# Issue order on the sync queue: scheduled loads against weight prefetch and spill stores

A Trainium2 kernel in raw Bass, reviewed for correctness before it was run.

## The reference

~~~python
import jax, jax.numpy as jnp
from jax import lax
import numpy as np
import math
D_MODEL = 2048
BATCH = 1
SEQ = 256
DEPTH = 1
N_DN_HEADS = 8
DN_HEAD_DIM = 128
DN_WIDTH = N_DN_HEADS * DN_HEAD_DIM
N_FOURIER_GROUPS = 8
FOURIER_GROUP_DIM = 128
FOURIER_WIDTH = N_FOURIER_GROUPS * FOURIER_GROUP_DIM
CONV_WIDTH = 5
CHUNK = 64
D_FF = 4 * D_MODEL
N_BRANCHES = 2
EPS = 1e-6
SPLIT_SIZES = (DN_WIDTH, DN_WIDTH, DN_WIDTH, DN_WIDTH, FOURIER_WIDTH, 4 * N_DN_HEADS, N_BRANCHES * D_MODEL)
IN_WIDTH = int(sum(SPLIT_SIZES))
SPLIT_POINTS = tuple(int(s) for s in np.cumsum(SPLIT_SIZES)[:-1])
def rms_norm(x, g):
    xf = x.astype(jnp.float32)
    y = xf * lax.rsqrt(jnp.mean(xf * xf, axis=-1, keepdims=True) + EPS)
    return (y * g.astype(jnp.float32)).astype(x.dtype)
def l2_norm(x):
    return x * lax.rsqrt(jnp.sum(x * x, axis=-1, keepdims=True) + EPS)
def centred_short_conv(u, w):
    c = u.shape[-1]
    pad = (CONV_WIDTH - 1) // 2
    return lax.conv_general_dilated(u, w[:, None, :].astype(u.dtype), window_strides=(1,),
                                    padding=[(pad, pad)], dimension_numbers=("NWC", "WIO", "NWC"),
                                    feature_group_count=c)
def gated_delta_rule_chunked(q, k, v, g, beta):
    b, h, t, dk = q.shape
    dv = v.shape[-1]
    n = t // CHUNK
    q = q.reshape(b, h, n, CHUNK, dk)
    k = k.reshape(b, h, n, CHUNK, dk)
    v = v.reshape(b, h, n, CHUNK, dv)
    gc = jnp.cumsum(g.reshape(b, h, n, CHUNK), axis=-1)
    beta = beta.reshape(b, h, n, CHUNK, 1)
    idx = jnp.arange(CHUNK)
    incl = idx[:, None] >= idx[None, :]
    strict = idx[:, None] > idx[None, :]
    diff = gc[..., :, None] - gc[..., None, :]
    decay = jnp.where(incl, jnp.exp(jnp.where(incl, diff, 0.0)), 0.0)
    kb = k * beta
    m = jnp.where(strict, jnp.einsum("bhnid,bhnjd->bhnij", kb, k) * decay, 0.0)
    a_mat = m + jnp.eye(CHUNK, dtype=m.dtype)
    rhs = jnp.concatenate([v * beta, kb * jnp.exp(gc)[..., None]], axis=-1)
    sol = lax.linalg.triangular_solve(a_mat, rhs, left_side=True, lower=True, unit_diagonal=True)
    u, w = sol[..., :dv], sol[..., dv:]
    qk = jnp.where(incl, jnp.einsum("bhnid,bhnjd->bhnij", q, k) * decay, 0.0)
    q_dec = q * jnp.exp(gc)[..., None]
    k_dec = k * jnp.exp(gc[..., -1:] - gc)[..., None]
    g_last = jnp.exp(gc[..., -1])
    xs = tuple(jnp.moveaxis(a, 2, 0) for a in (q_dec, k_dec, u, w, qk, g_last))
    def step(s, inp):
        qd, kd, uc, wc, qkc, gl = inp
        v_new = uc - jnp.einsum("bhck,bhkv->bhcv", wc, s)
        o = jnp.einsum("bhck,bhkv->bhcv", qd, s) + jnp.einsum("bhij,bhjv->bhiv", qkc, v_new)
        s = s * gl[..., None, None] + jnp.einsum("bhck,bhcv->bhkv", kd, v_new)
        return s, o
    s0 = jnp.zeros((b, h, dk, dv), jnp.float32)
    _, o = lax.scan(step, s0, xs)
    return jnp.moveaxis(o, 0, 2).reshape(b, h, t, dv)
def gated_deltanet_branch(q, k, v, z, scal, conv_w, a_log_f, a_log_b, dt_b_f, dt_b_b, g_head, w_up):
    b, t, _ = q.shape
    dtype = q.dtype
    qkv = jax.nn.silu(centred_short_conv(jnp.concatenate([q, k, v], axis=-1), conv_w)).astype(jnp.float32)
    q, k, v = jnp.split(qkv, 3, axis=-1)
    heads = lambda a: a.reshape(b, t, N_DN_HEADS, DN_HEAD_DIM).transpose(0, 2, 1, 3)
    q = l2_norm(heads(q)) * (DN_HEAD_DIM ** -0.5)
    k = l2_norm(heads(k))
    v = heads(v)
    scal = scal.astype(jnp.float32).transpose(0, 2, 1)
    beta_f, beta_b, a_f, a_b = jnp.split(scal, 4, axis=1)
    beta_f, beta_b = jax.nn.sigmoid(beta_f), jax.nn.sigmoid(beta_b)
    g_f = -jnp.exp(a_log_f.astype(jnp.float32))[:, None] * jax.nn.softplus(a_f + dt_b_f.astype(jnp.float32)[:, None])
    g_b = -jnp.exp(a_log_b.astype(jnp.float32))[:, None] * jax.nn.softplus(a_b + dt_b_b.astype(jnp.float32)[:, None])
    o_f = gated_delta_rule_chunked(q, k, v, g_f, beta_f)
    flip = lambda a: jnp.flip(a, axis=2)
    o_b = flip(gated_delta_rule_chunked(flip(q), flip(k), flip(v), flip(g_b), flip(beta_b)))
    o = (o_f + o_b).transpose(0, 2, 1, 3)
    o = o * lax.rsqrt(jnp.mean(o * o, axis=-1, keepdims=True) + EPS) * g_head.astype(jnp.float32)
    o = o * jax.nn.silu(z.astype(jnp.float32).reshape(b, t, N_DN_HEADS, DN_HEAD_DIM))
    return o.reshape(b, t, DN_WIDTH).astype(dtype) @ w_up
def fourier_branch(f, w_lin):
    b, t, _ = f.shape
    fg = f.astype(jnp.float32).reshape(b, t, N_FOURIER_GROUPS, FOURIER_GROUP_DIM)
    fr = jnp.real(jnp.fft.fft2(fg, axes=(1, 3), norm="ortho"))
    return fr.reshape(b, t, FOURIER_WIDTH).astype(f.dtype) @ w_lin
def first_inputs(seed: int = 0) -> dict:
    key = jax.random.key(seed)
    ks = jax.random.split(key, 20)
    nrm = lambda k, shape, fan_in: jax.random.normal(k, shape, jnp.float32) * (fan_in ** -0.5)
    gain = lambda k, shape: 1.0 + 0.02 * jax.random.normal(k, shape, jnp.float32)
    a_log = lambda k: jnp.log(jax.random.uniform(k, (DEPTH, N_DN_HEADS), jnp.float32, 1.0, 16.0))
    def dt_bias(k):
        dt = jnp.exp(jax.random.uniform(k, (DEPTH, N_DN_HEADS), jnp.float32, np.log(1e-3), np.log(1e-1)))
        return dt + jnp.log(-jnp.expm1(-dt))
    return {
        "x": jax.random.normal(ks[0], (BATCH, SEQ, D_MODEL), jnp.float32),
        "g_mix": gain(ks[1], (DEPTH, D_MODEL)),
        "w_in": nrm(ks[2], (DEPTH, D_MODEL, IN_WIDTH), D_MODEL),
        "conv_w": nrm(ks[3], (DEPTH, CONV_WIDTH, 3 * DN_WIDTH), CONV_WIDTH),
        "a_log_fwd": a_log(ks[4]),
        "a_log_bwd": a_log(ks[5]),
        "dt_bias_fwd": dt_bias(ks[6]),
        "dt_bias_bwd": dt_bias(ks[7]),
        "g_dn_head": gain(ks[8], (DEPTH, DN_HEAD_DIM)),
        "w_dn_up": nrm(ks[9], (DEPTH, DN_WIDTH, D_MODEL), DN_WIDTH),
        "w_fourier": nrm(ks[10], (DEPTH, FOURIER_WIDTH, D_MODEL), FOURIER_WIDTH),
        "w_o": nrm(ks[11], (DEPTH, D_MODEL, D_MODEL), D_MODEL),
        "g_mlp": gain(ks[12], (DEPTH, D_MODEL)),
        "w_mlp_up": nrm(ks[13], (DEPTH, D_MODEL, D_FF), D_MODEL),
        "w_mlp_down": nrm(ks[14], (DEPTH, D_FF, D_MODEL), D_FF),
        "g_final": gain(ks[15], (D_MODEL,)),
    }
def first_block(x, g_mix, w_in, conv_w, a_log_fwd, a_log_bwd, dt_bias_fwd, dt_bias_bwd, g_dn_head,
              w_dn_up, w_fourier, w_o, g_mlp, w_mlp_up, w_mlp_down, g_final):
    for l in range(DEPTH):
        h = rms_norm(x, g_mix[l])
        proj = h @ w_in[l]
        q, k, v, z, f, scal, gates = jnp.split(proj, SPLIT_POINTS, axis=-1)
        y_a = gated_deltanet_branch(q, k, v, z, scal, conv_w[l], a_log_fwd[l], a_log_bwd[l],
                                    dt_bias_fwd[l], dt_bias_bwd[l], g_dn_head[l], w_dn_up[l])
        y_f = fourier_branch(f, w_fourier[l])
        gate_a, gate_f = jnp.split(jax.nn.sigmoid(gates), N_BRANCHES, axis=-1)
        x = x + (gate_a * y_a + gate_f * y_f) @ w_o[l]
        h = rms_norm(x, g_mlp[l])
        x = x + jnp.square(jax.nn.relu(h @ w_mlp_up[l])) @ w_mlp_down[l]
    return rms_norm(x, g_final)
N_MEM = 256
BRANCH_W = 1024
N_BRANCH = 3
CHUNK_2 = 128
SG_GROUPS = 8
SG_GROUP_W = BRANCH_W // SG_GROUPS
SSM_GROUP_W = 16
SSM_GROUPS = BRANCH_W // SSM_GROUP_W
SSM_STATE = 64
XA_HEADS = 4
XA_HEAD_DIM = BRANCH_W // XA_HEADS
N_IN = 7 * BRANCH_W + N_BRANCH * D_MODEL
DT_MIN = 1e-3
DT_MAX = 1e-1
EIG_CLIP = 1e-4
def rms_norm_2(x, g):
    xf = x.astype(jnp.float32)
    y = xf * lax.rsqrt(jnp.mean(xf * xf, axis=-1, keepdims=True) + EPS)
    return (y * g.astype(jnp.float32)).astype(x.dtype)
def layer_norm(x, g, b):
    xf = x.astype(jnp.float32)
    mu = jnp.mean(xf, axis=-1, keepdims=True)
    xc = xf - mu
    y = xc * lax.rsqrt(jnp.mean(xc * xc, axis=-1, keepdims=True) + EPS)
    return (y * g.astype(jnp.float32) + b.astype(jnp.float32)).astype(x.dtype)
def spatial_gating(u, v, ln_g, ln_b, w_s, b_s):
    bsz, seq, _ = v.shape
    n_chunks = seq // CHUNK_2
    vn = layer_norm(v, ln_g, ln_b).reshape(bsz, n_chunks, CHUNK_2, SG_GROUPS, SG_GROUP_W)
    causal = jnp.tril(jnp.ones((CHUNK_2, CHUNK_2), dtype=bool))
    w = jnp.where(causal[None], w_s, 0).astype(vn.dtype)
    z = jnp.einsum('gts,bcsgd->bctgd', w, vn) + b_s.T[None, None, :, :, None].astype(vn.dtype)
    return u * z.reshape(bsz, seq, BRANCH_W)
def s5_branch(u, a_re, a_im, log_dt, b_re, b_im, c_re, c_im, d, glu_w, glu_b):
    bsz, seq, _ = u.shape
    f32 = jnp.float32
    uf = u.astype(f32).reshape(bsz, seq, SSM_GROUPS, SSM_GROUP_W)
    lam = lax.complex(jnp.minimum(a_re.astype(f32), -EIG_CLIP), a_im.astype(f32))
    dt = jnp.exp(log_dt.astype(f32))[:, None]
    lam_bar = jnp.exp(lam * dt)
    b_mat = lax.complex(b_re.astype(f32), b_im.astype(f32))
    b_bar = ((lam_bar - 1) / lam)[:, :, None] * b_mat
    c_mat = lax.complex(c_re.astype(f32), c_im.astype(f32))
    bu = jnp.einsum('bsgh,gph->bsgp', uf.astype(jnp.complex64), b_bar)
    a_el = jnp.broadcast_to(lam_bar, bu.shape)
    def combine(left, right):
        a_l, s_l = left
        a_r, s_r = right
        return a_r * a_l, a_r * s_l + s_r
    _, states = lax.associative_scan(combine, (a_el, bu), axis=1)
    y = jnp.einsum('bsgp,ghp->bsgh', states, c_mat).real + d.astype(f32) * uf
    y = jax.nn.gelu(y.reshape(bsz, seq, BRANCH_W)).astype(u.dtype)
    return y * jax.nn.sigmoid(y @ glu_w + glu_b)
def memory_cross_attention(q, mem_n, w_k, w_v):
    bsz, seq, _ = q.shape
    n_mem = mem_n.shape[1]
    qh = q.reshape(bsz, seq, XA_HEADS, XA_HEAD_DIM)
    k = (mem_n @ w_k).reshape(bsz, n_mem, XA_HEADS, XA_HEAD_DIM)
    v = (mem_n @ w_v).reshape(bsz, n_mem, XA_HEADS, XA_HEAD_DIM)
    scores = jnp.einsum('bshd,bmhd->bhsm', qh, k).astype(jnp.float32) * (XA_HEAD_DIM ** -0.5)
    p = jax.nn.softmax(scores, axis=-1).astype(v.dtype)
    o = jnp.einsum('bhsm,bmhd->bshd', p, v)
    return o.reshape(bsz, seq, BRANCH_W)
def hybrid_layer(x, mem, pre_g, post_g, mem_g, w_in, sg_ln_g, sg_ln_b, sg_w, sg_b,
                 a_re, a_im, log_dt, b_re, b_im, c_re, c_im, d, glu_w, glu_b,
                 xa_wk, xa_wv, w_branch, w_out):
    bsz, seq, _ = x.shape
    h = rms_norm_2(x, pre_g)
    proj = h @ w_in
    splits = [BRANCH_W * i for i in range(1, 8)]
    a_u, a_v, a_g, b_x, b_g, x_q, x_g, gate_logits = jnp.split(proj, splits, axis=-1)
    y_a = spatial_gating(a_u, a_v, sg_ln_g, sg_ln_b, sg_w, sg_b) * jax.nn.silu(a_g)
    y_b = s5_branch(b_x, a_re, a_im, log_dt, b_re, b_im, c_re, c_im, d, glu_w, glu_b) * jax.nn.silu(b_g)
    y_x = memory_cross_attention(x_q, rms_norm_2(mem, mem_g), xa_wk, xa_wv) * jax.nn.silu(x_g)
    ys = jnp.stack([y_a, y_b, y_x], axis=2)
    branch = jnp.einsum('bsnc,ncd->bsnd', ys, w_branch)
    gates = jax.nn.sigmoid(gate_logits.reshape(bsz, seq, N_BRANCH, D_MODEL))
    merged = jnp.sum(gates * branch, axis=2)
    out = merged @ w_out
    return x + rms_norm_2(out, post_g)
def second_inputs(seed: int = 0) -> dict:
    key = jax.random.key(seed)
    ks = jax.random.split(key, 26)
    f32 = jnp.float32
    def nrm(k, shape, scale):
        return jax.random.normal(k, shape, f32) * scale
    L, D, W = DEPTH, D_MODEL, BRANCH_W
    G, H, P = SSM_GROUPS, SSM_GROUP_W, SSM_STATE
    x = nrm(ks[0], (BATCH, SEQ, D), 1.0)
    mem = nrm(ks[1], (BATCH, N_MEM, D), 1.0)
    pre_norm_g = 1.0 + nrm(ks[2], (L, D), 0.05)
    post_norm_g = 1.0 + nrm(ks[3], (L, D), 0.05)
    mem_norm_g = 1.0 + nrm(ks[4], (L, D), 0.05)
    w_in = nrm(ks[5], (L, D, N_IN), D ** -0.5)
    sg_ln_g = 1.0 + nrm(ks[6], (L, W), 0.05)
    sg_ln_b = nrm(ks[7], (L, W), 0.01)
    sg_w = nrm(ks[8], (L, SG_GROUPS, CHUNK_2, CHUNK_2), 0.5 * CHUNK_2 ** -0.5)
    sg_b = 1.0 + nrm(ks[9], (L, SG_GROUPS, CHUNK_2), 0.1)
    ssm_a_re = -0.5 + nrm(ks[10], (L, G, P), 0.01)
    ssm_a_im = jnp.broadcast_to(math.pi * jnp.arange(P, dtype=f32), (L, G, P))
    ssm_log_dt = jax.random.uniform(ks[11], (L, G), f32, math.log(DT_MIN), math.log(DT_MAX))
    ssm_b_re = nrm(ks[12], (L, G, P, H), (2 * H) ** -0.5)
    ssm_b_im = nrm(ks[13], (L, G, P, H), (2 * H) ** -0.5)
    ssm_c_re = nrm(ks[14], (L, G, H, P), P ** -0.5)
    ssm_c_im = nrm(ks[15], (L, G, H, P), P ** -0.5)
    ssm_d = nrm(ks[16], (L, G, H), 0.5)
    glu_w = nrm(ks[17], (L, W, W), W ** -0.5)
    glu_b = nrm(ks[18], (L, W), 0.01)
    xa_wk = nrm(ks[19], (L, D, W), D ** -0.5)
    xa_wv = nrm(ks[20], (L, D, W), D ** -0.5)
    w_branch = nrm(ks[21], (L, N_BRANCH, W, D), W ** -0.5)
    w_out = nrm(ks[22], (L, D, D), D ** -0.5)
    return {'x': x, 'mem': mem, 'pre_norm_g': pre_norm_g, 'post_norm_g': post_norm_g,
            'mem_norm_g': mem_norm_g, 'w_in': w_in, 'sg_ln_g': sg_ln_g, 'sg_ln_b': sg_ln_b,
            'sg_w': sg_w, 'sg_b': sg_b, 'ssm_a_re': ssm_a_re, 'ssm_a_im': ssm_a_im,
            'ssm_log_dt': ssm_log_dt, 'ssm_b_re': ssm_b_re, 'ssm_b_im': ssm_b_im,
            'ssm_c_re': ssm_c_re, 'ssm_c_im': ssm_c_im, 'ssm_d': ssm_d, 'glu_w': glu_w,
            'glu_b': glu_b, 'xa_wk': xa_wk, 'xa_wv': xa_wv, 'w_branch': w_branch, 'w_out': w_out}
def second_block(x, mem, pre_norm_g, post_norm_g, mem_norm_g, w_in, sg_ln_g, sg_ln_b, sg_w, sg_b,
              ssm_a_re, ssm_a_im, ssm_log_dt, ssm_b_re, ssm_b_im, ssm_c_re, ssm_c_im, ssm_d,
              glu_w, glu_b, xa_wk, xa_wv, w_branch, w_out):
    for l in range(DEPTH):
        x = hybrid_layer(x, mem, pre_norm_g[l], post_norm_g[l], mem_norm_g[l], w_in[l],
                         sg_ln_g[l], sg_ln_b[l], sg_w[l], sg_b[l],
                         ssm_a_re[l], ssm_a_im[l], ssm_log_dt[l], ssm_b_re[l], ssm_b_im[l],
                         ssm_c_re[l], ssm_c_im[l], ssm_d[l], glu_w[l], glu_b[l],
                         xa_wk[l], xa_wv[l], w_branch[l], w_out[l])
    return x
def setup_inputs(seed=0):
    out = dict(first_inputs(seed))
    for name, value in second_inputs(seed + 1).items():
        if name != "x":
            out[name + "_2"] = value
    return out
def reference(
    x, g_mix, w_in, conv_w, a_log_fwd, a_log_bwd, dt_bias_fwd, dt_bias_bwd, g_dn_head, w_dn_up,
    w_fourier, w_o, g_mlp, w_mlp_up, w_mlp_down, g_final, mem_2, pre_norm_g_2, post_norm_g_2,
    mem_norm_g_2, w_in_2, sg_ln_g_2, sg_ln_b_2, sg_w_2, sg_b_2, ssm_a_re_2, ssm_a_im_2,
    ssm_log_dt_2, ssm_b_re_2, ssm_b_im_2, ssm_c_re_2, ssm_c_im_2, ssm_d_2, glu_w_2, glu_b_2,
    xa_wk_2, xa_wv_2, w_branch_2, w_out_2,
):
    x = first_block(
        x, g_mix, w_in, conv_w, a_log_fwd, a_log_bwd, dt_bias_fwd, dt_bias_bwd, g_dn_head,
        w_dn_up, w_fourier, w_o, g_mlp, w_mlp_up, w_mlp_down, g_final,
    )
    return second_block(
        x, mem_2, pre_norm_g_2, post_norm_g_2, mem_norm_g_2, w_in_2, sg_ln_g_2, sg_ln_b_2,
        sg_w_2, sg_b_2, ssm_a_re_2, ssm_a_im_2, ssm_log_dt_2, ssm_b_re_2, ssm_b_im_2,
        ssm_c_re_2, ssm_c_im_2, ssm_d_2, glu_w_2, glu_b_2, xa_wk_2, xa_wv_2, w_branch_2,
        w_out_2,
    )
_drawn_inputs = setup_inputs
def setup_inputs(seed=0):
    import zlib
    import numpy as np
    out = dict(_drawn_inputs(seed))
    spreads = {}
    factors = {'g_mix': 3.306,
     'g_dn_head': 6.559,
     'mem_norm_g_2': 8.0,
     'sg_ln_g_2': 30.955,
     'sg_ln_b_2': 200.0,
     'ssm_a_re_2': 64.0,
     'ssm_a_im_2': 24.024,
     'ssm_log_dt_2': 27.656,
     'ssm_b_re_2': 33.912,
     'ssm_b_im_2': 34.272,
     'ssm_c_re_2': 32.52,
     'ssm_c_im_2': 34.688,
     'glu_w_2': 25.193,
     'glu_b_2': 200.0,
     'g_mlp': 8.0,
     'sg_b_2': 5.139,
     'ssm_d_2': 3.3}
    for name, (base, spread) in spreads.items():
        noise = np.random.default_rng([zlib.crc32(name.encode()), seed]).standard_normal(out[name].shape)
        drawn = base * np.exp(spread * noise) if base else spread * noise
        out[name] = __import__('jax').numpy.asarray(drawn.astype(out[name].dtype))
    for name, factor in factors.items():
        out[name] = (out[name] * factor).astype(out[name].dtype)
    return out
~~~

## The kernel before

This version passed the check below.

Parts that the change does not touch are left out, as marked.

~~~python
from contextlib import ExitStack
import numpy as np
import concourse.bass as bass
from concourse import mybir
F32 = mybir.dt.float32
F32R = mybir.dt.float32r
ALU = mybir.AluOpType
ACT = mybir.ActivationFunctionType
AX = mybir.AxisListType
P = 128
T = 256
NT = T // P
D = 2048
KD = D // P
W = 1024
KW = W // P
HD = 128
NW = 512
KU = 4
UE = KU * NW
RAW = 4
HIGH = 4
AHEAD = 3
EPS = 1e-6
NPIECE = 8
LEVELS = (1, 2, 4, 8, 16, 32)
MAGIC = 12582912.0
TWO_PI = (6.28125, 0.0019340515136718750, 1.2556659146e-06)
# ... lines 29 to 59 left out
CHUNKS = weight_chunks()
INDEX = {(c[0], c[1]): i for i, c in enumerate(CHUNKS)}
FIRST = list(np.cumsum([0] + [c[2] for c in CHUNKS]))
FIRST = [int(f) for f in FIRST]
UNITS = FIRST[-1]
EMPTIED = [sum(1 for c in CHUNKS[:i + 1] if c[3] == by) * NT for i in range(len(CHUNKS))
# ... lines 66 to 70 left out
SPILLED = {"w_z": ACT.Silu, "w_gate_f": ACT.Sigmoid, "w_gate_a": ACT.Sigmoid,
# ... lines 72 to 75 left out
SPILLS = [i for i, c in enumerate(CHUNKS) if c[0] in SPILLED]
SPILL_OF = {i: k for k, i in enumerate(SPILLS)}
SMALL = [("ident", 128), ("g_mix", 16), ("ones", 128), ("LE", 128), ("GE", 128), ("GT", 128), ("LT", 128), ("causal", 128),
# ... lines 79 to 86 left out
NSMALL = _n
# ... lines 88 to 114 left out
SSM_STRIDE = 3
def schedule():
# ... lines 117 to 125 left out
    for half in (0, 1):
# ... lines 127 to 131 left out
        at = end("w_v", half)
        steps = delta_steps(half)
        places = 2 * ((end("w_q", 1) - 4 if half == 0 else end("w_gate_a", 3) - 1) - at) - 1
        for i, step in enumerate(steps):
            put_at(2 * at + 1 + i * places // len(steps), *step)
    put(end("w_gate_a", 3) - 1, "load_z")
    for k in range(8):
# ... lines 139 to 218 left out
SCHED = schedule()
LOOP0 = FIRST[INDEX[("w_mlp_up", 2)]]
LOOP_UNITS = 32
LOOPS = 3
# ... lines 223 to 242 left out
KB = 1024
def build(nc, t_in, out, old, new):
    with ExitStack() as ctx:
        sem = lambda n: ctx.enter_context(nc.semaphore(n))
        base = -(-nc.sbuf_base // 64) * 64
        ctx.enter_context(nc.sbuf_tensor("arena", [P, 52984], F32))
# ... lines 249 to 350 left out
        acc = ctx.enter_context(nc.psum_tensor("acc", [P, 2, NT, NW], F32))
        banks = ctx.enter_context(nc.psum_tensor("banks", [P, 4, NW], F32))
        spilled = nc.dram_tensor("spilled", [len(SPILLS), NT, P, NW], F32).ap()
# ... lines 354 to 379 left out
        BANK_OF = old["bank"] if old else {}
# ... lines 381 to 385 left out
        RG, EM, EB, MM = (lambda d: wb[d]), (lambda d: wb[2 + d]), (lambda d: wb[4 + d]), (lambda d: wb[6 + d])
        QK, MT = (lambda d: wb[8 + d]), (lambda d: wb[10 + d])
# ... lines 388 to 397 left out
        RMS = {"x": 80, "mlp": 82, "pre": 84, "mem": 86, "final": 88, "out": 90}
        rms = lambda tag, t: st_[:, RMS[tag] + t:RMS[tag] + t + 1]
        pre_gain = st_[:, 124:140]
        A_FREE = {"heads": end("w_gate_a", 3), "mlp": end("w_dn_up", 3), "pre": end("w_mlp_up", 2 * NPIECE - 1)}
        JOBS = {
# ... lines 403 to 419 left out
                 wide(cols["mem_g"][:, kt:kt + 4], P)) for kt in range(0, KD, 4)]
        for p in range(NPIECE):
            for j in range(2):
                JOBS[f"hidden{p}.{j}"] = [
                    (rows_src(hidden, t, 4 * j), b_dst(KW * (p % 2) + 4 * j, t), "square", None)
                    for t in range(NT)]
        def operand(name):
            if name in ("w_o", "w_out"):
                return lambda k: (b_hi[k // KW][:, k % KW, :], b_lo[k // KW][:, k % KW, :])
            if name in ("w_fourier", "w_branch0"):
                return lambda k: (b_hi[0][:, k, :], b_lo[0][:, k, :])
            if name in ("glu_w",):
                return lambda k: (b_hi[1][:, k, :], b_lo[1][:, k, :])
            if name.startswith("w_mlp_down"):
                i = int(name[10:]) % 2
                return lambda k: (b_hi[i][:, k, :], b_lo[i][:, k, :])
            if name.startswith("xa_w"):
                return lambda k: (m_hi[:, k, :], m_lo[:, k, :])
            first = KW if name == "w_branch1" else 0
            return lambda k: (a_hi[:, first + k, :], a_lo[:, first + k, :])
        spill = lambda name, n: spilled[SPILL_OF[INDEX[(name, n)]]].rearrange("t p n -> p t n")
        spills_until = lambda name, n, t: 16 * ((NT * SPILL_OF[INDEX[(name, n)]] + t) // RAW + 1)
        block = ctx.enter_context(nc.Block())
        def value(me, static, per):
            return static if me.it is None else static + me.it * per
        def drive(me, slot_work, after_loop):
            n = 0
            while n < UNITS:
                if n == LOOP0:
                    start = me.count
                    me.per = {k: v for k, v in (old or {}).get("per", {}).items()} if old else \
                        {"act": 0, "dve": 0, "pe": 0, "pool": 0}
                    with me.eng.Fori(0, LOOPS) as it:
                        me.it = it
                        for m in range(LOOP_UNITS):
                            slot_work(n + m)
                    me.it = None
                    per = me.count - start
                    new.setdefault("per", {})[me.key] = per
                    me.count += per * (LOOPS - 1)
                    for j in range(2):
                        for key, x in (("act", "hi"), ("dve", "lo")):
                            if me.key == key:
                                new[f"hidden{NPIECE - 2}.{j}.{x}"] = (key, me.count)
                                for k in range(NT):
                                    new[f"hidden{NPIECE - 2}.{j}.{k}.{x}"] = (key, me.count)
                    after_loop()
                    n += LOOPS * LOOP_UNITS
                    continue
                slot_work(n)
                n += 1
        def run_steps(me, steps, place):
            if 2 * LOOP0 <= place < 2 * (LOOP0 + LOOP_UNITS):
                local = (place - 2 * LOOP0 - 1) / 2
                for s, piece, j in ((4, 1, 0), (8, 1, 1), (20, 2, 0), (24, 2, 1)):
                    if local == s:
                        steps["hidden"](piece, j)
                return
            for step in SCHED.get(place, []):
                if step[0] in steps:
                    steps[step[0]](*step[1:])
        CHUNK_END = {FIRST[i + 1] - 1: i for i in range(len(CHUNKS))}
        CHUNK_AT = {}
        for i in range(len(CHUNKS)):
            for u in range(CHUNKS[i][2]):
                CHUNK_AT[FIRST[i] + u] = i
        @block.sync
        def _(sp):
            me = Side("sp", sp, done, old, new)
            def weight(n, it=None):
                if n >= RAW:
                    value = n - RAW + 1
                    sp.wait_ge(pe_used, value if it is None else value + it * LOOP_UNITS)
                if it is None:
                    src = t_in["w"][n]
                else:
                    src = t_in["w"][bass.ds(n + it * LOOP_UNITS, 1)].rearrange("a p n -> (a p) n")
                sp.dma_start(raw[:, n % RAW, :], src).then_inc(landed[n % RAW], 16)
            def load(dst, src, landing):
                sp.dma_start(dst, src).then_inc(landing, 16)
            def load_spilled(dst, matrix, n, landing):
                for t in range(NT):
                    k = (NT * SPILL_OF[INDEX[(matrix, n)]] + t) % RAW
                    sp.wait_ge(spill_stored[k], spills_until(matrix, n, t))
                sp.dma_start(dst, spill(matrix, n)).then_inc(landing, 16)
            def load_rows(dst, matrix, landing):
                for n in range(2):
                    load_spilled(dst[:, :, n * NW:(n + 1) * NW], matrix, n, landing)
            def load_z():
                sp.wait_ge(pe_done, me.at("scan1.3.out.PE"))
                sp.wait_ge(dve_done, me.at("scan1.3.out.DVE"))
                load_rows(z_rows[:, :, :, :].rearrange("p t h c -> p t (h c)"), "w_z", loaded["z"])
            def load_gate(k):
                m = "w_gate_f" if k < 4 else "w_gate_a"
                if k < 2:
                    for n in (2, 3):
                        for t in range(NT):
                            sp.wait_ge(spill_stored[(2 * n + t) % RAW], spills_until("w_gate_a", n, t))
                elif k < 6:
                    sp.wait_ge(dve_emptied, emptied(INDEX[("w_fourier", k - 2)], "dve"))
                else:
                    sp.wait_ge(dve_done, me.at(f"w_dn_up{k - 6}.y"))
                load_spilled(gate_in[:, k % 2], m, k % 4, loaded[f"gate{k % 2}"])
            def load_x():
                sp.wait_ge(act_done, me.at("heads.hi"))
                sp.wait_ge(dve_done, me.at("heads.lo"))
                load(x_rows[:, :, :], t_in["x"].rearrange("t p n -> p t n"), loaded["x2"])
            def load_mem(t):
                if t == 0:
                    sp.wait_ge(pe_done, me.at("y.T"))
                else:
                    sp.wait_ge(pe_done, me.at("mem0.T"))
                    sp.wait_ge(dve_done, me.at("mem0.inv"))
                load(mem_rows[:, :], t_in["mem"][t], loaded["mem"])
            def load_g_final():
                sp.wait_ge(pe_used, end(f"w_mlp_down{NPIECE - 2}", 3))
                load(gain[:, :], t_in["g_final"], loaded["g_final"])
            def load_c():
                sp.wait_ge(pe_done, me.at("pre.T"))
                load(c_in[:, 0], t_in["c_re"], loaded["c"])
                load(c_in[:, 1], t_in["c_im"], loaded["c"])
            def load_u():
                sp.wait_ge(pe_done, me.at("pre.T"))
                load_rows(u_rows, "w2_bx", loaded["u"])
            def load_b_pad(ct):
                if ct >= 2:
                    sp.wait_ge(pe_done, me.at(f"ssm{2 * ct - 3}.bu"))
                else:
                    for t in range(NT):
                        sp.wait_ge(spill_stored[2 + t], spills_until("xa_wk", 1, t))
                load(b_pad[:, ct % 2], t_in["b_pad"][ct], loaded[f"b_pad{ct % 2}"])
            def load_gating():
                sp.wait_ge(pe_done, me.at("ssm16.y"))
                sp.wait_ge(dve_done, me.at("ssm15.DVE"))
                sp.wait_ge(pool_done, me.at("ssm15.POOL"))
                load_rows(av, "w2_av", loaded["av"])
                load_rows(au, "w2_au", loaded["au"])
                load_rows(ag, "w2_ag", loaded["ag"])
                load(ln_gb[:, :, :], t_in["ln_gb"], loaded["ln_gb"])
                load(w_sg[:, :, :], t_in["w_sg"], loaded["w_sg"])
            def load_memory():
                sp.wait_ge(act_done, me.at("sg.hi"))
                sp.wait_ge(dve_done, me.at("sg.lo"))
                load_rows(km_rows, "xa_wk", loaded["km"])
                load_rows(vm, "xa_wv", loaded["vm"])
            def load_xq():
                sp.wait_ge(pe_done, me.at("km.T"))
                load_rows(xq_rows, "w2_xq", loaded["xq"])
            def load_xg():
                sp.wait_ge(act_done, me.at("xa3.out"))
                sp.wait_ge(pe_done, me.at("xa3.score"))
                load_rows(xg_rows, "w2_xg", loaded["xg"])
                load(glu_b[:, :], t_in["glu_b"], loaded["glu_b"])
            def load_gate2(k):
                j, n = (0, 2, 1)[k // 4], k % 4
                if k < 2:
                    for c in (2, 3):
                        for t in range(NT):
                            sp.wait_ge(spill_stored[(2 * c + t) % RAW], spills_until("w2_gate2", c, t))
                elif k < 6:
                    sp.wait_ge(dve_emptied, emptied(INDEX[("w_branch0", k - 2)], "dve"))
                else:
                    sp.wait_ge(dve_done, me.at(f"w_branch{(0, 2, 1)[(k - 2) // 4]}{(k - 2) % 4}.y"))
                load_spilled(gate_in[:, k % 2], f"w2_gate{j}", n, loaded[f"gate{k % 2}"])
            def load_bg():
                sp.wait_ge(pe_done, me.at("gelu_rows.T"))
                load_rows(bg_rows, "w2_bg", loaded["bg"])
            def load_post_g():
                sp.wait_ge(pe_done, me.at("glu.T"))
                load(post_gain[:, :], t_in["post_g"], loaded["post_g"])
            def store(i):
                k = SPILL_OF[i]
                for t in range(NT):
                    sp.wait_ge(act_emptied, emptied(i, "act") - NT + t + 1)
                    b = (NT * k + t) % RAW
                    src = stage_b if CHUNKS[i][0].startswith("xa_w") else stage
                    sp.dma_start(spilled[k, t], src[:, b, :]).then_inc(spill_stored[b], 16)
            steps = {"load_z": load_z, "load_gate": load_gate, "load_x": load_x, "load_mem": load_mem,
                     "load_g_final": load_g_final, "load_c": load_c, "load_u": load_u,
                     "load_b_pad": load_b_pad, "load_gating": load_gating, "load_memory": load_memory,
                     "load_xq": load_xq, "load_xg": load_xg, "load_gate2": load_gate2,
                     "load_bg": load_bg, "load_post_g": load_post_g}
            for n in range(KU):
                load(x_rows[:, :, n * NW:(n + 1) * NW],
                     t_in["x"].rearrange("t p n -> p t n")[:, :, n * NW:(n + 1) * NW], loaded[f"x_{n}"])
                if n == 0:
                    load(small[:, 0:P + KD], t_in["small"][:, 0:P + KD], loaded["small"])
                weight(n)
            load(small[:, P + KD:], t_in["small"][:, P + KD:], loaded["rest"])
            load(w_sc[:, :], t_in["w_sc"], loaded["w_sc"])
            load(dft[:, :], t_in["dft"], loaded["dft"])
            load(level_in[:, :], t_in["level"], loaded["level"])
            ends = {FIRST[i + 1] - 1: i for i in SPILLS}
            n = 0
            while n < UNITS:
                if n == LOOP0:
                    with sp.Fori(0, LOOPS) as it:
                        for m in range(LOOP_UNITS):
                            weight(n + m + RAW, it)
                    n += LOOPS * LOOP_UNITS
                    continue
                if n + RAW < UNITS:
                    weight(n + RAW)
                if n in ends:
                    store(ends[n])
                run_steps(me, steps, 2 * n)
                run_steps(me, steps, 2 * n + 1)
                n += 1
            for t in range(NT):
                for h in range(2):
                    sp.wait_ge(dve_done, me.at(f"out{t}{h}"))
                    sp.dma_start(out[0, t * P:(t + 1) * P, h * W:(h + 1) * W], y_rows[:, t, h * W:(h + 1) * W])\
                        .then_inc(out_stored, 16)
            sp.wait_ge(out_stored, 16 * 2 * NT)
        @block.scalar
        def _(act):
            me = Side("act", act, done, old, new)
            ts_user = [None, None]
            ts_turn = [0]
            def split(n):
                act.wait_ge(landed[n % RAW], value(me, 16 * (n // RAW + 1), 16 * LOOP_UNITS // RAW))
                if n >= HIGH:
                    act.wait_ge(pe_used, value(me, n - HIGH + 1, LOOP_UNITS))
                act.activation(w_hi[:, n % HIGH, :], raw[:, n % RAW, :], ACT.Copy)\
                   .then_inc(hi_split, 1)
            def job(tag, j):
                src, dst, mode, g = JOBS[tag][j]
                if mode == "plain":
                    act.wait_ge(pe_done, me.at(f"{tag}.{j}.T"))
                    act.activation(dst[0], four(bank_of(tag, j)), ACT.Copy)\
                        .then_inc(act_done, me.done(f"{tag}.{j}.hi", f"{tag}.hi"))
                    return
                k = ts_turn[0] % 2
                ts_turn[0] += 1
                if mode == "square":
                    if ts_user[k] and me.it is None:
                        act.wait_ge(dve_done, me.at(f"{ts_user[k]}.lo"))
                    act.wait_ge(pe_done, me.at(f"{tag}.{j}.T"))
                    act.activation(ts[:, k, :], bank_of(tag, j), ACT.Square)\
                        .then_inc(act_done, me.done(f"{tag}.{j}.tmp"))
                    act.wait_ge(act_done, me.here())
                else:
                    act.wait_ge(dve_done, me.at(f"{tag}.{j}.tmp"))
                act.activation(dst[0], four(ts[:, k, :]), ACT.Copy)\
                    .then_inc(act_done, me.done(f"{tag}.{j}.hi", f"{tag}.hi"))
                ts_user[k] = f"{tag}.{j}"
            def jobs(tag):
                for j in range(len(JOBS[tag])):
                    job(tag, j)
            def rows_in(tag, n):
                if tag in A_FREE:
                    act.wait_ge(pe_used, A_FREE[tag])
                job(tag, 2 * n)
                job(tag, 2 * n + 1)
            def heads_in(j):
                act.wait_ge(pe_used, A_FREE["heads"])
                job("heads", j)
            def root(tag, c, n):
                act.wait_ge(dve_done, me.at(tag + ".inv"))
                act.activation(st_[:, c:c + n], st_[:, c:c + n], ACT.Sqrt)\
                    .then_inc(act_done, me.done(tag + ".rinv"))
            def empty(i):
                name, n, _, by = CHUNKS[i]
                if by != "act":
                    return
                act.wait_ge(pe_used, value(me, FIRST[i + 1], LOOP_UNITS))
                norm = "x" if i <= INDEX[("w_gate_a", 3)] else "mlp" if name == "w_mlp_up" else \
                    "mem" if name.startswith("xa_w") else "pre"
                if n == 0 and me.it is None:
                    ready = {"w_f": "x.rinv", "w_mlp_up": "mlp.rinv", "xa_wv": "mem1.rinv"}.get(name)
                    if ready:
                        act.wait_ge(act_done, me.at(ready))
                    elif name == "w2_bx":
                        act.wait_ge(dve_done, me.at("pre.scale"))
                for t in range(NT):
                    src, func = acc[:, i % 2, t, :], ACT.Copy
                    if name == "w_f":
                        dst = f_rows[:, t, n * NW:(n + 1) * NW]
                    elif name in ("w_q", "w_k", "w_v"):
                        dst = qkv[:, ("w_q", "w_k", "w_v").index(name), t, :]
                        if n == 1 and name == "w_q" and t == 0:
                            act.wait_ge(pe_done, me.at("scan0.3.out.PE"))
                            act.wait_ge(dve_done, me.at("scan0.3.out.DVE"))
                    elif name == "w_mlp_up":
                        dst, func = hidden[:, t, (n % 2) * NW:(n % 2 + 1) * NW], ACT.Relu
                    else:
                        k, func = NT * SPILL_OF[i] + t, SPILLED[name]
                        dst = (stage_b if name.startswith("xa_w") else stage)[:, k % RAW, :]
                        if k >= RAW:
                            act.wait_ge(spill_stored[k % RAW], 16 * (k // RAW))
                    act.activation(dst, src, func, scale=rms(norm, t)).then_inc(act_emptied, 1)
            def tables():
                act.wait_ge(loaded["rest"], 16)
                act.wait_ge(loaded["w_sc"], 16)
                act.activation(flat(w_sc_hi[:, :, :]), w_sc[:, :], ACT.Copy).then_inc(act_done, me.done("w_sc.hi"))
                act.wait_ge(loaded["level"], 16)
                act.activation(levels[:, :], level_in[:, :], ACT.Copy).then_inc(act_done, me.done("levels"))
            def xo_in(j):
                act.wait_ge(pe_used, end("w2_gate2", 3))
                job("xo", j)
            def scalars(part):
                if part == 0:
                    act.wait_ge(pe_done, me.at("scT.proj"))
                    act.activation(scT[0:32, :], bank_of("scT", 0)[0:32, 0:T], ACT.Copy)\
                        .then_inc(act_done, me.done("scT"))
                if part == 1:
                    act.wait_ge(pe_done, me.at("sc.proj"))
                    b = bank_of("sc", 0)
                    act.wait_ge(act_done, me.at("x.rinv"))
                    for t in range(NT):
                        act.activation(beta[:, 16 * t:16 * t + 16], b[:, 32 * t:32 * t + 16], ACT.Sigmoid, scale=rms("x", t))\
                            .then_inc(act_done, me.done("beta"))
                if part == 2:
                    act.wait_ge(dve_done, me.at("sc.xa"))
                    act.activation(tmp_a, xa, ACT.Abs).then_inc(act_done, me.done())
                    act.wait_ge(act_done, me.here())
                    act.activation(tmp_a, tmp_a, ACT.Exp, scale=-1.0).then_inc(act_done, me.done("sc.exp"))
                    act.activation(e_alog, cols["a_log"], ACT.Exp).then_inc(act_done, me.done("sc.ealog"))
                if part == 3:
                    act.wait_ge(dve_done, me.at("sc.plus1"))
                    act.activation(tmp_b, tmp_a, ACT.Ln).then_inc(act_done, me.done("sc.ln"))
            def decays():
                act.wait_ge(pe_done, me.at("sc.sums"))
                act.activation(e_sc, bank_of("dec", 0)[:, 0:128], ACT.Exp).then_inc(act_done, me.done("e_sc"))
            def fourier(g):
                if g >= 1:
                    act.wait_ge(pe_done, me.at(f"fourier{g}.out"))
                    act.activation(b_hi[0][:, g - 1, :], bank_of("f_out", g)[:, 0:T], ACT.Copy)\
                        .then_inc(act_done, me.done(f"fourier{g}.hi"))
                if g < 8:
                    act.wait_ge(pe_done, me.at(f"fourier{g}.time"))
                    act.activation(fp[:, g % 2, :], bank_of("f_time", g), ACT.Copy)\
                        .then_inc(act_done, me.done(f"fourier{g}.P"))
            def conv_in(half, x, part):
                for b in range(2 if part == 0 else 0):
                    act.wait_ge(pe_done, me.at(f"conv{half}{x}.T{b}"))
                    act.wait_ge(pool_done, me.at(f"pad{half}"))
                    if (half, x) != (0, 0):
                        act.wait_ge(dve_done, me.at(f"conv{half}{x - 1}.sum" if x else f"conv{half - 1}2.sum"))
                    act.activation(padT[:, 2 * b:2 * b + 2, 2:2 + T], bank_of(f"conv{half}{x}",
                        b).rearrange("p (h c) -> p h c", h=2), ACT.Copy)\
                        .then_inc(act_done, me.done(f"conv{half}{x}.pad{b}"))
                if part == 0:
                    return
                act.wait_ge(dve_done, me.at(f"conv{half}{x}.sum"))
                act.activation(flat(convT[:, :, :]), flat(convT[:, :, :]), ACT.Silu)\
                    .then_inc(act_done, me.done(f"conv{half}{x}.silu"))
                if x < 2:
                    act.wait_ge(act_done, me.here())
                    act.activation(flat(squares[:, :, :]), flat(convT[:, :, :]), ACT.Square)\
                        .then_inc(act_done, me.done(f"conv{half}{x}.sq"))
            def conv_norm(half, x):
                act.wait_ge(dve_done, me.at(f"conv{half}{x}.inv"))
                act.activation(flat(squares[:, :, :]), flat(squares[:, :, :]), ACT.Sqrt,
                    scale=1.0 / HD if x == 0 else 1.0)\
                    .then_inc(act_done, me.done(f"conv{half}{x}.rinv"))
            def conv_back(half, x):
                for t in range(NT):
                    act.wait_ge(pe_done, me.at(f"v{half}.T{t}"))
                    act.activation(v_rows[:, t].rearrange("p h c -> p (h c)"), bank_of(f"v{half}", t), ACT.Copy)\
                        .then_inc(act_done, me.done(f"v{half}.rows{t}"))
            def decay(half, t):
                for d in range(2):
                    act.wait_ge(pe_done, me.at(f"decay{half}{t}.D{d}"))
                    if (half, t) != (0, 0):
                        act.wait_ge(pool_done, me.at(f"solT{prev(half, t)}.{d}"))
                    if (half, t) == (1, 0):
                        act.wait_ge(dve_done, me.at("scan0.3.out.DVE"))
                    act.activation(EM(d), bank_of(f"decay{half}{t}", d), ACT.Exp)\
                        .then_inc(act_done, me.done(f"decay{half}{t}.E{d}"))
            def turn(half, t):
                for d in range(2):
                    act.wait_ge(pe_done, me.at(f"turn{half}{t}.M{d}"))
                    act.activation(MT(d), bank_of(f"turnM{half}{t}", d), ACT.Copy)\
                        .then_inc(act_done, me.done(f"turn{half}{t}.MT{d}"))
                for d in range(2):
                    act.wait_ge(pe_done, me.at(f"turn{half}{t}.Q{d}"))
                    act.activation(qkT[:, t, d].rearrange("p h c -> p (h c)"), bank_of(f"turnQ{half}{t}", d),
                        ACT.Copy)\
                        .then_inc(act_done, me.done(f"turn{half}{t}.QT{d}"))
            def solve_y(half, t, n):
                for d in range(2):
                    act.wait_ge(pe_done, me.at(f"solve{half}{t}{n}.Y{d}"))
                    if n == 1:
                        act.wait_ge(dve_done, me.at(f"turn{half}{t}.X{d}"))
                    act.activation(MM(d), bank_of(f"solveY{half}{t}{n}", d), ACT.Copy)\
                        .then_inc(act_done, me.done(f"solve{half}{t}{n}.Yc{d}"))
            def scan_new(half, st):
                for d in range(2):
                    c, t, rs = chunk_of(st, d)
                    act.wait_ge(pe_done, me.at(f"scan{half}.{st}.new{d}"))
                    act.activation(EB(d)[rs, :], bank_of(f"scanN{half}{st}", d)[rs, :], ACT.Copy)\
                        .then_inc(act_done, me.done(f"scan{half}.{st}.vnew{d}"))
            def ssm_small(part):
                T_ = lambda i: ssm_t[:, i, :]
                if part == 0:
                    act.wait_ge(act_done, me.at("pre.hi"))
                    act.activation(T_(0), cols["log_dt"], ACT.Exp).then_inc(act_done, me.done("ssm.dt"))
                if part == 1:
                    act.wait_ge(dve_done, me.at("ssm.ab"))
                    act.activation(T_(4), T_(1), ACT.Exp).then_inc(act_done, me.done())
                    act.activation(T_(5), T_(1), ACT.Tanh, scale=0.5).then_inc(act_done, me.done())
                    act.activation(T_(6), T_(3), ACT.Sin).then_inc(act_done, me.done())
                    act.activation(T_(7), T_(3), ACT.Sin, scale=0.5).then_inc(act_done, me.done("ssm.sin"))
            def ssm_u():
                for j in range(4):
                    t, q = j // 2, j % 2
                    act.wait_ge(pe_done, me.at(f"uT.{j}.T"))
                    act.activation(uT[:, 4 * q:4 * q + 4, t * P:(t + 1) * P], four(bank_of("uT", j)), ACT.Copy)\
# ... lines 829 to 863 left out
            def glu_rest():
                act.wait_ge(dve_emptied, emptied(INDEX[("glu_w", 1)], "dve"))
                act.activation(flat(glu[:, :, :]), flat(glu[:, :, :]), ACT.Sigmoid)\
                    .then_inc(act_done, me.done("glu.sig"))
            steps = {"tables": tables, "scalars": scalars, "decays": decays, "fourier": fourier, "conv_in": conv_in, "conv_norm": conv_norm,
                     "conv_back": conv_back, "decay": decay, "turn": turn, "solve_y": solve_y,
                     "scan_new": scan_new, "heads_norm": lambda part: root("heads", 64, 16) if part == 1 else None,
# ... lines 871 to 889 left out
            def slot_work(n):
                run_steps(me, steps, 2 * n)
                if n + AHEAD < UNITS:
                    split(n + AHEAD)
                if n in CHUNK_END:
                    empty(CHUNK_END[n])
                run_steps(me, steps, 2 * n + 1)
            def after_loop():
                ts_user[:] = [f"hidden{NPIECE - 2}.1.0"] * 2
# ... lines 899 to 901 left out
        def _(pool):
# ... lines 903 to 1008 left out
            def ssm_small(part):
# ... lines 1010 to 1017 left out
                pool.memset(c_pad[:, :, :, :], 0.0).then_inc(pool_done, me.done("cpad.zero"))
            steps = {"conv_in": lambda half, x, part: pads(half) if (x, part) == (0, 0) else None,
                     "key_rows": key_rows, "gram": gram, "decay": decay, "turn": turn, "solve_x": solve_x,
                     "scan_new": scan_new, "ssm": ssm, "sg_norm": sg_norm, "ssm_small": ssm_small}
            for n in range(UNITS):
                if not LOOP0 <= n < LOOP0 + LOOP_UNITS:
                    run_steps(me, steps, 2 * n)
                    run_steps(me, steps, 2 * n + 1)
        @block.vector
        def _(dve):
# ... lines 1028 to 1341 left out
            def ssm_small(part):
                T_ = lambda i: ssm_t[:, i, :]
# ... lines 1344 to 1611 left out
            def tables():
# ... lines 1613 to 1615 left out
                dve.tensor_tensor(flat(w_sc_lo[:, :, :]), w_sc[:, :], flat(w_sc_hi[:, :, :]).bitcast(F32), ALU.subtract)\
                    .then_inc(dve_done, me.done("w_sc.lo"))
            steps = {"tables": tables, "scalars": scalars, "fourier": fourier, "conv_in": conv_in,
                     "conv_norm": conv_norm, "key_rows": key_rows, "decay": decay, "turn": turn, "solve_x": solve_x,
                     "scan_in": scan_in, "scan_out": scan_out, "heads_norm": heads_norm, "heads_in": heads_in,
# ... lines 1621 to 1637 left out
            def slot_work(n):
                run_steps(me, steps, 2 * n)
                if n + AHEAD < UNITS:
                    split(n + AHEAD)
                if n in CHUNK_END:
                    empty(CHUNK_END[n])
                run_steps(me, steps, 2 * n + 1)
            def after_loop():
                ts_user[:] = [f"hidden{NPIECE - 2}.1.0"] * 2
# ... lines 1647 to 1656 left out
        def _(pe):
# ... lines 1658 to 1682 left out
            def unit(n, part):
# ... lines 1684 to 1688 left out
                if u == 0 and part == 0:
                    if me.it is not None and n < LOOP0 + 8:
                        pe.wait_ge(dve_emptied,
                                   value(me, emptied(i - 2, "dve") - (NT if n == LOOP0 else 0), 8 * NT))
                    if i >= 2:
                        by = CHUNKS[i - 2][3]
# ... lines 1695 to 2012 left out
            def hidden_jobs(p, j):
                pe.wait_ge(act_emptied, value(me, emptied(INDEX[("w_mlp_up", 2 * p + j)], "act"), 4 * NT))
                jobs(f"hidden{p}.{j}")
            steps = {"scalars": scalars, "decays": decays, "fourier": fourier, "conv_in": conv_in, "conv_norm": conv_norm,
                     "conv_back": conv_back, "key_rows": key_rows, "gram": gram, "decay": decay, "turn": turn,
                     "solve_y": solve_y, "solve_x": solve_x, "scan_in": scan_in, "scan_new": scan_new,
# ... lines 2019 to 2026 left out
            def slot_work(n):
                unit(n, 0)
                run_steps(me, steps, 2 * n)
                unit(n, 1)
                run_steps(me, steps, 2 * n + 1)
            def after_loop():
                last_use[:] = [f"hidden{NPIECE - 2}.1.0.hi"] * 4
# ... lines 2034 to 2094 left out
def program(nc, shapes, marks):
    t_in = {k: nc.dram_tensor(f"in_{k}", shape, F32, kind="ExternalInput").ap() for k, shape in shapes.items()}
    out = nc.dram_tensor("out_0", (1, T, D), F32, kind="ExternalOutput").ap()
# ... lines 2098 to 2111 left out
~~~

## The change

The sync engine streams weight units, stores spilled projection chunks to DRAM, and issues the scheduled loads from `SCHED`. This change issues the loads of a unit one turn sooner, right after the previous unit's weight and store. They then no longer queue behind `weight(n + RAW)`, which waits for the PE to finish the unit. The dynamic MLP loop keeps its own form, and the loads of the unit after it are issued as soon as it ends.

~~~diff
--- before.py
+++ after.py
@@ -616,16 +616,19 @@
                     with sp.Fori(0, LOOPS) as it:
                         for m in range(LOOP_UNITS):
                             weight(n + m + RAW, it)
                     n += LOOPS * LOOP_UNITS
+                    run_steps(me, steps, 2 * n)
+                    run_steps(me, steps, 2 * n + 1)
                     continue
                 if n + RAW < UNITS:
                     weight(n + RAW)
                 if n in ends:
                     store(ends[n])
-                run_steps(me, steps, 2 * n)
-                run_steps(me, steps, 2 * n + 1)
                 n += 1
+                if n != LOOP0:
+                    run_steps(me, steps, 2 * n)
+                    run_steps(me, steps, 2 * n + 1)
             for t in range(NT):
                 for h in range(2):
                     sp.wait_ge(dve_done, me.at(f"out{t}{h}"))
                     sp.dma_start(out[0, t * P:(t + 1) * P, h * W:(h + 1) * W], y_rows[:, t, h * W:(h + 1) * W])\
~~~

## The check

The check is the build for the chip, then a run in the instruction-level simulator with its race detector on. The run must end, and the outputs must be finite and agree with the reference within bounds. The ways it can end:

A. it passes
B. a data race: two accesses to the same memory (SBUF, PSUM or DRAM) that nothing orders, a PSUM bank conflict among them
C. a semaphore race: a wait that different increments can meet, or an increment or clear that is not ordered with a wait and can change what the wait sees
D. deadlock or hang: instructions wait on each other for ever, whether the build finds the cycle, the simulator stops, or the run times out
E. NaN or inf turns up in an output or on the way
F. wrong values: finite, but they differ from the reference by more than the check allows
G. a read of memory that was never written or still holds another tile's data, or an access out of bounds
H. the build refuses the kernel: no space, an operand or instruction that the hardware rules do not allow, or a check of the builder such as low-precision accumulation
I. the chip stops the program with an error

## The review, before the run

**What moves.** The old turn n on SP ran `weight(n + RAW)`, `store(ends[n])`, then the steps of places 2n and 2n+1. The new order runs the steps of unit n after `weight(n + 3)` and `store(n - 1)`, but before `weight(n + 4)` and `store(n)`. SP is an in-order queue, so any wait inside a step now holds back that weight and that store.

**Weights behind a blocked step.** While SP waits in a step of unit n, units up to n+3 have been issued.
- ACT and DVE in slot n call `split(n + AHEAD)`, which is n+3. That split needs `landed` for n+3 and `pe_used >= n`.
- The PE needs only unit n, so every event of slot n can still happen.
- The old code also tolerated events of slot n+1 that follow `split(n + 4)`. The new code does not. A step placed one slot ahead of such an event would now hang.

**load_z.** It sits at U = `end("w_gate_a", 3) - 1`. The delta steps of half 1 end at place 2U-1 or before, so `scan1.3.out` needs nothing past slot U-1. This is safe if `w_z` was stored earlier.

**Stores behind a blocked step (least trusted).** Several steps wait for SP's own stores.
- `load_gate(0)` and `load_gate(1)` wait on all four `spill_stored` slots for `w_gate_a` chunks 2 and 3.
- `load_gate2(0)` and `load_gate2(1)` do the same for `w2_gate2` chunks 2 and 3.
- `load_b_pad(0)` and `load_b_pad(1)` wait for `xa_wk` chunk 1.
- `load_u` waits through `load_spilled` for `w2_bx` chunk 1.

Chunk 3 of `w_gate_a` is stored at n = `end("w_gate_a", 3) - 1`. That is the unit at which `put(end("w_gate_a", 3) - 1, "load_z")` places its load, and the `load_gate` loop follows directly. A gate load at the same unit was legal before, because `store` preceded `run_steps` in the turn.

Now SP would wait for `spills_until("w_gate_a", 3, t)`. The last 16 of that count come from a DMA further down the same queue. Nothing else increments `spill_stored`, so the wait never ends, weights stop at U+3, and every engine runs dry.

At unit `end(...)` the step would still follow the store and be safe. The placement lines are not shown. `w_fourier` has K = 1024, so a chunk is two units, and gate 0 is consumed at about `end("w_gate_a", 3) + 1`. That argues for the earliest legal place, which was `end - 1`.

**Stage reuse.** `act.wait_ge(spill_stored[k % RAW], 16 * (k // RAW))` needs only the store from two spilled chunks back. That store is issued before the steps of the current unit. Safe.

**Data races.** Every load keeps its explicit waits. Only the implied `pe_used >= n + 1`, and `act_emptied` at chunk ends, are lost. The buffers they could cover (`z_rows`, `gate_in`, `x_rows`, `av`) carry their own `pe_done`, `dve_done` or `spill_stored` waits. Some risk stays because the arena overlays are not shown.

**Semaphore counts.** The number and order of the loads on each `loaded[...]` are unchanged, so thresholds hold.

**Loop edges.**
- At `LOOP0` the steps are skipped, as before.
- After the loop, n is LOOP0+96 and weights up to n+3 have been issued, matching the straight code.
- Places 0 and 1 are no longer visited, but the initial loads are issued inline.
- Places of `UNITS` are now visited and are probably empty.

**Numerics, shapes and layouts** are untouched.

Chances: A 36, B 5, C 1, D 54, E 1, F 1, G 1, H 1, I 0.

Forecast: D

## The result

The version deadlocked.

~~~text
DeadlockException: Deadlock detected!
simulate(): machine quiescent with 45 timeline(s) still parked — deadlock:
  core 0 I-10628: parked on DeviceAcquire { device: Engine { engine: PE, component: WAIT_STAGE }, role: OTHER, parts: DeviceParts { mask: 65535, mode: 0 } }
  core 0 I-10628: parked on SemWait { wait: SyncWait { sync_type: semaphore, id: 109, ant_name: Some("lo_split"), wait_mode: sem_ge_imm, wait_value: Some(76), wait_reg: None }, receive_overhead_ns: 29 }
  core 0 I-10629: parked on DeviceAcquire { device: Engine { engine: PE, component: WAIT_STAGE }, role: OTHER, parts: DeviceParts { mask: 65535, mode: 0 } }
  core 0 I-10630: parked on DeviceAcquire { device: Engine { engine: PE, component: WAIT_STAGE }, role: OTHER, parts: DeviceParts { mask: 65535, mode: 0 } }
  core 0 I-10631: parked on DeviceAcquire { device: Engine { engine: PE, component: WAIT_STAGE }, role: OTHER, parts: DeviceParts { mask: 65535, mode: 0 } }
  core 0 I-10632: parked on DeviceAcquire { device: Engine { engine: PE, component: WAIT_STAGE }, role: OTHER, parts: DeviceParts { mask: 65535, mode: 0 } }
  core 0 I-10633: parked on DeviceAcquire { device: Engine { engine: PE, component: WAIT_STAGE }, role: OTHER, parts: DeviceParts { mask: 65535, mode: 0 } }
  core 0 I-10634: parked on DeviceAcquire { device: Engine { engine: PE, component: WAIT_STAGE }, role: OTHER, parts: DeviceParts { mask: 65535, mode: 0 } }
  core 0 I-10635: parked on DeviceAcquire { device: Engine { engine: PE, component: WAIT_STAGE }, role: OTHER, parts: DeviceParts { mask: 65535, mode: 0 } }
  core 0 I-1064
~~~

## The repair

A later version passed the same check. Against the failing version:

~~~diff
--- before.py
+++ after.py
@@ -618,20 +618,22 @@
                             weight(n + m + RAW, it)
                     n += LOOPS * LOOP_UNITS
                     run_steps(me, steps, 2 * n)
                     run_steps(me, steps, 2 * n + 1)
                     continue
                 if n + RAW < UNITS:
                     weight(n + RAW)
                 if n in ends:
                     store(ends[n])
+                    run_steps(me, steps, 2 * n)
+                    run_steps(me, steps, 2 * n + 1)
                 n += 1
-                if n != LOOP0:
+                if n != LOOP0 and n not in ends:
                     run_steps(me, steps, 2 * n)
                     run_steps(me, steps, 2 * n + 1)
             for t in range(NT):
                 for h in range(2):
                     sp.wait_ge(dve_done, me.at(f"out{t}{h}"))
                     sp.dma_start(out[0, t * P:(t + 1) * P, h * W:(h + 1) * W], y_rows[:, t, h * W:(h + 1) * W])\
                         .then_inc(out_stored, 16)
             sp.wait_ge(out_stored, 16 * 2 * NT)
         @block.scalar
~~~

## Why

The fault is the place of the scheduled steps in the SP turn. The failing version ends a turn with `n += 1` and then `run_steps(me, steps, 2 * n)`. The steps of unit n therefore stand before `weight(n + RAW)` and `store(ends[n])` of the same unit. SP is one in-order queue, so a step that waits for the store of its own unit waits for something behind itself.

The message fits one unit. The matrices on x with K = 2048 are `w_f`, `w_q`, `w_k`, `w_v` and `w_z` with 2 chunks each, and the two gates with 4 each. That is 18 chunks. At `KD` / `KU` = 4 units per chunk they make 72 units, so the last unit of `w_gate_a` chunk 3 is 71. `load_z` is put at `end("w_gate_a", 3) - 1`, which is also 71, and a loop over eight `k` follows.

In code order, the steps of unit 71 run at the end of turn 70, after `weight(74)`. Behind them in turn 71 stand `weight(75)` and the store of `w_gate_a` chunk 3.

The waiter is `load_gate`. For k < 2 it waits on `spills_until("w_gate_a", n, t)` for n = 2 and 3. Ten chunks of the 18 are spilled and chunk 3 of `w_gate_a` is the last, with spill index 9. Its pieces 18 and 19 use slots 2 and 3, and the value asked for is 16 * (18 // 4 + 1) = 80. The stores up to turn 70 bring those slots to 64. The missing 16 come from the store in turn 71, behind the waiter.

The other engines then run dry.
- The PE can finish unit 74, and ACT can empty chunk 3 into `stage`, but nothing stores it.
- In slot 72, ACT's `split(75)` waits for `landed[3]` to reach 16 * 19 = 304. It stays at 288, because `weight(75)` was never issued.
- The low split of unit 75 is missing too. The PE parks on `lo_split` with `wait_value: Some(76)`, which is units 0 to 75 at one increment per unit.

A step blocked at unit 72 would have let `weight(75)` go out first, so the value points to unit 71.

In the repair, the two `run_steps` lines inside `if n in ends:` put the steps of a storing unit back behind its weight and its store. The condition `n not in ends` stops the same steps from running early as well. This is a cure: the awaited store now precedes the waiter in the queue. `load_gate2`, `load_b_pad` and `load_u` wait for spills too and lie beyond the point the run reached. In other units the steps still run early. The stores they can need belong to earlier units and are already issued.

The `n != LOOP0` test and the two `run_steps` lines after the loop are the same in both versions and have nothing to do with the fault.

Some points stay open. The printed part of the message shows only the PE, not SP's parked wait. The bodies of `weight_chunks` and `put`, the lines that place `load_gate`, and the increments of `lo_split` are left out, so the order of the chunks behind unit 71 is inferred. The repair moves both the weight and the store ahead of the steps, so it does not by itself prove which one was needed. `load_z` shares unit 71. Its wait on `scan1.3.out` is an unlikely cause, since the delta steps of half 1 end by place 141, which is in unit 70. No run tried moving only the store.

## On a chip

It would hang on a chip as well: SP would wait for an increment that only a DMA further down its own instruction stream gives, and the execute would end in a timeout. This rests on the order of the code and on the Trainium skill's page "Debugging Trainium Hangs", which names unsatisfiable semaphore waits as a usual cause of a hang. It was not run on a chip.

## The review in hindsight

The review was right in letter and mechanism. The deciding step was to look for SP steps that wait on SP's own stores and to compare their unit with that of the store: "The last 16 of that count come from a DMA further down the same queue." Its prediction that "weights stop at U+3" agrees with the message: with U = 71 the last weight is 74, and the PE lacks unit 75.

For this hang the main open point was the placement of `load_gate`. The review inferred it from `load_z` at `end("w_gate_a", 3) - 1`, from the loop right after it, and from the early use of gate 0. It also kept apart the two cases, unit end - 1 and unit end, of which only the first hangs. It cleared `load_z` by bounding the places of the delta steps, and nothing in the run contradicts that. No real flaw shows.

## What to carry to other kernels

When waits are moved earlier in an in-order queue, list for each wait the instruction that raises its semaphore, and check first those raised by the same queue. A wait placed in a queue ahead of the only instruction that can complete its count never ends, even if only one unit of many has that shape. Check the units where a store and a dependent load share one turn, because the old order inside the turn may have been the only thing that made the placement legal. The first unit that a starved engine lacks, less the prefetch depth, can lead back to the blocked steps: here unit 75 less `RAW` = 4 gives the steps of unit 71.
